# A change to a kernel

A Trainium2 kernel in Tile. Each change is traced through the code before it is run; then its result is given, and at the end why.

## The inputs

From the reference program:

~~~python
D_MODEL = 1024
BATCH = 1
SEQ = 256
DEPTH = 2
CHUNK = 64
N_EVEN = (DEPTH + 1) // 2
N_ODD = DEPTH // 2
EPS = 1e-6
NEG_INF = -1e30
FOX_HEADS = 8
FOX_HEAD_DIM = 64
FOX_WIDTH = FOX_HEADS * FOX_HEAD_DIM
Q_BLOCK = 2 * CHUNK
POOL_WINDOWS = (2, 4, 8, 16)
POOL_GROUPS = 4
POOL_GROUP_DIM = 128
POOL_WIDTH = POOL_GROUPS * POOL_GROUP_DIM
EVEN_IN_WIDTH = 3 * FOX_WIDTH + FOX_HEADS + POOL_WIDTH
EVEN_MIX_WIDTH = FOX_WIDTH + POOL_WIDTH
SSM_WIDTH = D_MODEL
SSM_GROUP = 16
SSM_GROUPS = SSM_WIDTH // SSM_GROUP
SSM_STATE = 64
DT_MIN = 1e-3
DT_MAX = 1e-1
D_FF = 2816
N_EXPERTS = 8
TOP_K = 2
kernel_name = "hybrid_fox_pool_s5_moe_trunk"
~~~

The reference program's inputs, by name, type and shape:

~~~text
x: float32 [1, 256, 1024]
even_mix_norm: float32 [1, 1024]
even_w_in: float32 [1, 1024, 2056]
even_b_forget: float32 [1, 8]
even_w_pool: float32 [1, 4, 128, 128]
even_pool_scale: float32 [1, 512]
even_w_out: float32 [1, 1024, 1024]
even_ffn_norm: float32 [1, 1024]
even_ffn_w1: float32 [1, 1024, 2816]
even_ffn_w3: float32 [1, 1024, 2816]
even_ffn_w2: float32 [1, 2816, 1024]
odd_mix_norm: float32 [1, 1024]
odd_w_in: float32 [1, 1024, 1024]
ssm_a_re: float32 [1, 64, 64]
ssm_a_im: float32 [1, 64, 64]
ssm_log_dt: float32 [1, 64]
ssm_b_re: float32 [1, 64, 64, 16]
ssm_b_im: float32 [1, 64, 64, 16]
ssm_c_re: float32 [1, 64, 16, 64]
ssm_c_im: float32 [1, 64, 16, 64]
ssm_d: float32 [1, 1024]
odd_w_glu_a: float32 [1, 1024, 1024]
odd_w_glu_b: float32 [1, 1024, 1024]
odd_moe_norm: float32 [1, 1024]
router_w: float32 [1, 1024, 8]
router_b: float32 [1, 8]
expert_w1: float32 [1, 8, 1024, 2816]
expert_w3: float32 [1, 8, 1024, 2816]
expert_w2: float32 [1, 8, 2816, 1024]
final_norm: float32 [1024]
~~~

## The kernel

This version passes the check below. Parts that the changes do not touch are left out, as marked.

~~~python
from contextlib import ExitStack
import concourse.bass as bass
from concourse import mybir
F32 = mybir.dt.float32
F32R = mybir.dt.float32r
BF16 = mybir.dt.bfloat16
I32 = mybir.dt.int32
U32 = mybir.dt.uint32
AF = mybir.ActivationFunctionType
OP = mybir.AluOpType
AX = mybir.AxisListType
PSUM = bass.MemoryType.PSUM
D = 1024
T = 256
KC = 8
DFF = 2816
NBLK = DFF // 256
NE = 8
EPS = 1e-6
NEG = -1e30
# ... lines 21 to 27 stand in the diff
    nc = tc.nc
    ve, sc, gp, pe = nc.vector, nc.scalar, nc.gpsimd, nc.tensor
    def ap(t, off, dims):
        return bass.AP(tensor=t.tensor, offset=t.offset + off, ap=dims)
    def f32(a):
        return a.bitcast(F32)
    def tpool(name, bufs=1, **kw):
        return tc.tile_pool(name=name, bufs=bufs, reuse_waits="tile", **kw)
    es = ExitStack()
    def pool(name, bufs=1, **kw):
        return es.enter_context(tpool(name, bufs, **kw))
    with es:
        const = pool("const")
        rawp = pool("raw", bufs=3)
        hip = pool("hi", bufs=6)
        ps_y = pool("psy", bufs=4, space=PSUM)
        ps_p = pool("psp", bufs=2, space=PSUM)
        ps_t = pool("pst", bufs=2, space=PSUM)
        def ytile():
            return ps_y.tile([128, 512], F32, name="y", tag="y")
        def ptile():
            return ps_p.tile([128, 512], F32, name="p", tag="p")
        def ttile():
            return ps_t.tile([128, 512], F32, name="t", tag="t")
        def after(*ins):
            e = ExitStack()
            for i in ins:
                e.enter_context(tc.issue_after(i.ins))
            return e
        ring = {"pools": [rawp] * 3, "i": 0}
        def raw_tile():
            p = ring["pools"][ring["i"] % len(ring["pools"])]
            ring["i"] += 1
            return p.tile([128, 2048], F32, name="raw", tag="raw")
        def load(w, i):
            r = raw_tile()
            nc.sync.dma_start(out=r, in_=ap(w, i * 128 * 2048, [[2048, 128], [1, 2048]]))
            return r
        ring2 = {"pools": [hip] * 6, "i": 0}
        class Halves:
            def __init__(self):
                self.a = []
# ... lines 70 to 73 left out
        def split(r, n=1):
            h, lo = Halves(), Halves()
            w = 1024 // n
            for k in range(2):
                p = ring2["pools"][ring2["i"] % len(ring2["pools"])]
                ring2["i"] += 1
                h.a.append(p.tile([128, 1024], F32R, name="hi", tag="hi"))
                lo.a.append(p.tile([128, 1024], F32R, name="lo", tag="lo"))
                for i in range(0, 1024, w):
                    c = slice(i, i + w)
                    d = slice(k * 1024 + i, k * 1024 + i + w)
                    sc.copy(h.a[k][:, c], r[:, d])
                    ve.tensor_sub(lo.a[k][:, c], r[:, d], f32(h.a[k][:, c]))
            return h, lo
        def mm3(o, lh, ll, rh, rl, start, stop):
            pe.matmul(o, lh, rh, start=start, stop=False)
            pe.matmul(o, lh, rl, start=False, stop=False)
            pe.matmul(o, ll, rh, start=False, stop=stop)
        xt = const.tile([128, 2, D], F32, name="xt")
        for tb in range(2):
            nc.sync.dma_start(out=xt[:, tb], in_=ap(x, tb * 128 * D, [[D, 128], [1, D]]))
        pk = const.tile([128, NPAR], F32, name="pk")
        nc.scalar.dma_start(out=pk, in_=ap(par, 0, [[NPAR, 128], [1, NPAR]]))
        gcol, bfg, prm = pk[:, 0:36], pk[:, 36:37], pk[:, 37:165].rearrange("p (a b) -> p a b", a=4)
# ... lines 98 to 100 left out
        ii = const.tile([128, 128], I32, name="ii")
        gp.iota(ii, pattern=[[1, 128]], base=0, channel_multiplier=-1)
        ident = const.tile([128, 128], F32, name="ident")
        iid = ve.tensor_scalar(ident, ii, 0.0, None, op0=OP.is_equal)
# ... lines 105 to 110 left out
        def keep_clock(n, *behind):
            with after(*behind):
                t = ttile()
                for _ in range(n):
                    pe.matmul(t[:, 0:128], ident, ident, start=True, stop=True)
        keep_clock(20)
        small = pool("small", bufs=1)
        def rms(src, junk):
# ... lines 119 to 122 left out
            i1 = ve.tensor_scalar(v, ssq, 1.0 / D, EPS, op0=OP.mult, op1=OP.add)
            r = small.tile([128, 2], F32, name="r", tag="r")
            return r, (i0, i1, gp.tensor_tensor(r, v, mhalf, op=OP.pow))
        def rms1(src, junk):
# ... lines 127 to 129 left out
            ve.tensor_scalar(v, ssq, 1.0 / D, EPS, op0=OP.mult, op1=OP.add)
            r = small.tile([128, 1], F32, name="r1", tag="r1")
            rms1.last = gp.tensor_tensor(r, v, mhalf[:, 0:1], op=OP.pow)
            return r
        def make_hT(src, gi, hh, hl, perm=False, tb_first=True, bank=ttile, parts=(0, 1)):
            for a in parts:
                for b in range(2):
                    t = bank()
                    blk = [(4 * b + k, a) for k in range(4)] if tb_first else \
                        [(4 * a + 2 * b + k // 2, k % 2) for k in range(4)]
                    for i, (kc, tb) in enumerate(blk):
                        pe.transpose(t[:, i * 128:(i + 1) * 128], src[:, tb, kc * 128:(kc + 1) * 128], ident)
                    w = 128 if tb_first else 256
                    low = []
                    for i in range(0, 512, w):
                        kc, tb = blk[i // 128]
                        g = gcol[:, gi * 8 + kc:gi * 8 + kc + 1]
                        sl = slice(tb * 128, tb * 128 + w)
# ... lines 148 to 152 left out
                        la = sc.activation(dh, s, AF.Copy, scale=g)
                        low.append((dl, s, g, f32(dh)))
                    for dl, s, g, dh in low:
                        last = la, ve.scalar_tensor_tensor(dl, s, g, dh, op0=OP.mult, op1=OP.subtract)
            return last
        mag = const.tile([128, 32], F32, name="mag")
        u = const.tile([128, 2, 32], F32, name="u")
        def s5_angles(q):
# ... lines 161 to 168 left out
            ve.tensor_scalar(kk, th_, 1.0 / (2 * PI), RND, op0=OP.mult, op1=OP.add)
            ve.tensor_scalar(kk, kk, RND, None, op0=OP.subtract)
            for cst in (6.28125, 0.0019350051879882812, 3.019916e-07):
                ve.scalar_tensor_tensor(th_, kk, -cst, th_, op0=OP.mult, op1=OP.add)
# ... lines 173 to 176 left out
            ve.scalar_tensor_tensor(th_, th_, -1.0, th_, op0=OP.mult, op1=OP.max)
            sc.activation(u[:, 0], th_, AF.Sin, scale=-1.0, bias=hpi)
        with ExitStack() as e0:
# ... lines 180 to 182 left out
            sel_i = a0.tile([128, 4, 8], I32, name="sel_i")
            gp.iota(sel_i, pattern=[[-32, 4], [-1, 8]], base=0, channel_multiplier=1)
            sel = a0.tile([128, 4, 8], F32, name="sel")
            ve.tensor_scalar(sel, sel_i, 0.0, None, op0=OP.is_equal)
            asel = a0.tile([128, 4], F32, name="asel")
            ve.tensor_reduce(asel, sel, axis=AX.X, op=OP.add)
# ... lines 189 to 191 left out
            ve.tensor_scalar(cneg, asel, -1.0, None, op0=OP.mult)
            msel = a0.tile([128, 8], F32, name="msel")
            ve.tensor_add(msel, sel[:, 1], sel[:, 3])
            nsel = a0.tile([128, 8], F32, name="nsel")
            ve.tensor_add(nsel, sel[:, 0], sel[:, 2])
# ... lines 197 to 201 left out
            ve.tensor_copy(identb, ident)
            cnt_i = a0.tile([128, 16], I32, name="cnt_i")
            gp.iota(cnt_i, pattern=[[1, 16]], base=1, channel_multiplier=0)
            invc = a0.tile([128, 4, 256], F32, name="invc")
            for g, w in enumerate((2, 4, 8, 16)):
                gp.memset(invc[:, g, 16:], 1.0 / w)
                ve.tensor_scalar(invc[:, g, 0:16], cnt_i, float(w), None, op0=OP.min)
# ... lines 209 to 213 left out
            xn = a0.tile([128, 2, D], F32, name="xn", tag="b8")
            with after(iid):
                for tb in range(2):
                    r0 = rms1(xt[:, tb], xn[:, tb])
                    xs_ = ve.tensor_scalar(xn[:, tb], xt[:, tb], r0, None, op0=OP.mult)
            h0h = a0.tile([128, KC, T], F32R, name="h0h")
            h0l = a0.tile([128, KC, T], F32R, name="h0l")
            la0 = make_hT(xn, 0, h0h, h0l, tb_first=False, bank=ytile)
            wfb = wfr.unsqueeze(2).to_broadcast([128, 8, 4, 8])
            with after(xs_):
                sc.copy(wfh[:, :, :, 0:8], wfb)
                ve.tensor_sub(wfl[:, :, :, 0:8], wfb, f32(wfh[:, :, :, 0:8]))
            def proj_T(i0):
                banks = None
                for s in range(2):
                    h, lo = split(load(wt, T_IN + i0 + s))
                    if banks is None:
                        banks = [ytile(), ytile()]
# ... lines 232 to 299 left out
            for s in range(2):
                h, lo = split(load(wt, T_IN + 6 + s))
# ... lines 302 to 379 left out
            for nb in range(2):
                ob = None
                for s in (1, 0):
                    h, lo = split(load(wt, T_OUT + 2 * nb + s))
# ... lines 384 to 394 left out
        gu = [None]
        def ffn_in(A, hh, hl, ntb, rs, ru):
            gs = []
            for tb in range(ntb):
                p = ptile()
                sl = slice(tb * 128, tb * 128 + 128)
                for s in range(2):
                    h, lo = A[s]
                    for k in range(4):
                        kc = 4 * s + k
                        mm3(p, hh[:, kc, sl], hl[:, kc, sl], h[:, k * 512:(k + 1) * 512],
                            lo[:, k * 512:(k + 1) * 512], kc == 0, kc == 7)
                g1 = gu[0].tile([128, 256], F32, name="g1", tag="g1")
                sc.activation(g1, p[:, 0:256], AF.Silu, scale=rs[:, tb:tb + 1])
                ve.scalar_tensor_tensor(g1, p[:, 256:512], ru[:, tb:tb + 1], g1, op0=OP.mult, op1=OP.mult)
                gs.append(g1)
            return gs
        def ffn_T(gs):
            ntb = len(gs)
            w = 128 * ntb
            t = ttile()
            v = t[:, 0:2 * w].rearrange("p (f t) -> p f t", f=2)
            for f in range(2):
                for tb in range(ntb):
                    i0 = pe.transpose(v[:, f, tb * 128:(tb + 1) * 128], gs[tb][:, f * 128:(f + 1) * 128], ident)
            th = gu[0].tile([128, 2, w], F32R, name="th", tag=f"th{ntb}", bufs=2)
            tl = gu[0].tile([128, 2, w], F32R, name="tl", tag=f"tl{ntb}", bufs=2)
            ffn_T.last = i0, sc.copy(th, v), ve.tensor_sub(tl, v, f32(th[:]))
            return th, tl
        def ffn_out(ys, th, tl, B, first, last, fs=(0, 1), tbs=None):
            h, lo = B
            n = len(ys)
            if n == 1 and last:
                for nb in range(2):
                    for f in range(2):
                        c = f * D + nb * 512
                        mm3(ys[0][nb], th[:, f], tl[:, f], h[:, c:c + 512], lo[:, c:c + 512], first and f == 0, f == 1)
                return
            for f, tb in ([(f, tb) for tb in tbs or range(n) for f in fs] if last else
                          [(f, tb) for f in fs for tb in tbs or range(n)]):
                sl = slice(tb * 128, tb * 128 + 128)
                for nb in range(2):
                    c = f * D + nb * 512
                    mm3(ys[tb][nb], th[:, f, sl], tl[:, f, sl], h[:, c:c + 512], lo[:, c:c + 512],
                        first and f == 0, last and f == 1)
# ... lines 440 to 462 left out
        with ExitStack() as e1:
# ... lines 464 to 467 left out
            la = make_hT(xt, 1, h1h, h1l)
# ... lines 469 to 481 left out
            def prep():
                with ExitStack() as e2:
# ... lines 484 to 603 left out
                    tab = pool("tab", 1, side="right")
                    rc = tab.tile([128, 32, 64], F32, name="rc", tag="t0")
                    rs_ = tab.tile([128, 32, 64], F32, name="rs_", tag="t1")
                    U = tab.tile([128, 32, 2, 32], F32, name="U", tag="t2")
# ... lines 608 to 623 left out
            ys = None
            prev = None
            for b in range(NBLK):
                with after(*((rsq, rv) if b == 1 else ())):
                    A = [split(load(wt, T_FFN + 3 * b + s)) for s in range(2)]
                gs = ffn_in(A, h1h, h1l, 2, r1, r1)
                if ys is None:
                    ys = [[ytile(), ytile()] for _ in range(2)]
                if prev is not None:
                    B = split(load(wt, T_FFN + 3 * b - 1))
                    if b == NBLK - 1:
                        ffn_out(ys, *prev, B, False, False, (0,))
                        nxt = ffn_T(gs)
                        ffn_out(ys, *prev, B, False, False, (1,))
                    else:
                        ffn_out(ys, *prev, B, b == 1, False)
                        nxt = ffn_T(gs)
                else:
                    nxt = ffn_T(gs)
                prev = nxt
# ... lines 644 to 652 left out
            def add(tb):
# ... lines 654 to 656 left out
            B = split(load(wt, T_FFN + 3 * NBLK - 1))
# ... lines 658 to 664 left out
            la = make_hT(xt, 2, h2h, h2l, perm=True, parts=(0,))
            ffn_out(ys, *prev, B, False, True, (1,), (1,))
            add(1)
            la = make_hT(xt, 2, h2h, h2l, perm=True, parts=(1,))
        tab, rc, rs_, U = tabs
# ... lines 670 to 674 left out
        def s5_in(gI):
# ... lines 676 to 690 left out
            sb_ = rs_[:, P4].unsqueeze(1).to_broadcast([128, 2, 4, 64])
            t1 = f3a.tile([128, 2, 4, 64], F32, name="t1", tag="t1")
            t2 = f3a.tile([128, 2, 4, 64], F32, name="t2", tag="t2")
            ve.tensor_mul(t1, ev, cb_)
            ve.tensor_mul(t2, ev, sb_)
            ep = f3a.tile([128, 2, 256], F32, name="ep", tag="ep")
            gp.tensor_add(ep[:, 0].rearrange("p (a c) -> p a c", a=4), t1[:, 0], t2[:, 1])
            ve.tensor_sub(ep[:, 1].rearrange("p (a c) -> p a c", a=4), t1[:, 1], t2[:, 0])
            dv = dc.rearrange("p a c -> p (a c)")
            for i in range(2):
                ve.tensor_tensor_scan(ep[:, i], dv, ep[:, i], 0.0, op0=OP.mult, op1=OP.add)
            zv = ep.rearrange("p i (a c) -> p i a c", a=4)
            t3 = f3a.tile([128, 2, 4, 64], F32, name="t3", tag="t1")
            t4 = f3a.tile([128, 2, 4, 64], F32, name="t4", tag="t2")
# ... lines 705 to 711 left out
        with e5:
            identp = f4.tile([128, 4, 32], F32, name="identp")
            ve.tensor_copy(identp, ident.rearrange("p (c j) -> p j c", j=4))
            uu = f4.tile([128, 2, D], F32, name="uu")
            with after(*la):
                r2, _ = rms(xt, uu[:, 0])
# ... lines 718 to 720 left out
            for nb in range(2):
                W = W0
                if nb:
                    with after(*la):
                        W = [split(load(wt, T_ODD + 2 * nb + s)) for s in range(2)]
                ub = [ytile(), ytile()]
                for tb in range(2):
                    sl = slice(tb * 128, tb * 128 + 128)
                    for s in range(2):
                        h, lo = W[s]
                        for k in range(4):
                            kc = 4 * s + k
                            mm3(ub[tb], h2h[:, kc, sl], h2l[:, kc, sl], h[:, k * 512:(k + 1) * 512],
                                lo[:, k * 512:(k + 1) * 512], kc == 0, kc == 7)
                    if nb == 1:
                        ins.append(s5_in(tb))
                if nb == 0:
                    t = ttile()
                    pe.matmul(t[:, 0:2], identp.rearrange("p a b -> p (a b)"), r2, start=True, stop=True)
                    ve.tensor_copy(r2p, t[:, 0:2])
                for tb in range(2):
                    o = uu[:, tb, nb * 512:nb * 512 + 512]
                    sc.activation(o, ub[tb], AF.Copy, scale=r2p[:, tb:tb + 1])
                    ve.transpose(U[:, nb * 16:nb * 16 + 16, tb], o.rearrange("p (a c) -> p a c", c=32))
        gpool = e8.enter_context(tpool("gpool", 1, side="right"))
        gh = gpool.tile([128, KC, T], F32R, name="gh")
        gl = gpool.tile([128, KC, T], F32R, name="gl")
        with ExitStack() as e4:
            f3 = e4.enter_context(tpool("f3", 1))
            def s5_mm(gI, um, xs):
                P4 = slice(4 * gI, 4 * gI + 4)
                w3 = (f3 if gI % 2 else f3a).tile([128, 8, 4, 2, 16], F32, name="w3", tag="w3", bufs=1)
                for g2 in range(2):
                    sc.activation(w3[:, :, :, g2], Wu[:, P4, :, 1:5].rearrange("p a i j h -> p (a i) j h"), AF.Copy,
                                  scale=cm[:, g2:g2 + 1])
                yb = ttile()
# ... lines 757 to 763 left out
                gg = f3.tile([64, 4, 4, 32], F32, name="gg", tag="gg", bufs=2)
# ... lines 765 to 767 left out
            def s5_T(gI, gg):
                t = ttile()
                for j in range(4):
                    pe.transpose(t[:, j * 64:(j + 1) * 64], gg[:, j].rearrange("p a n -> p (a n)"), ident[0:64, 0:64])
# ... lines 772 to 774 left out
                sc.copy(hv, tv)
                ve.tensor_sub(lv, tv, f32(hv))
            def glu(bk, W, kc, tb=(0, 1)):
                h, lo = W
                k = kc % 4
                for b in tb:
                    sl = slice(b * 128, b * 128 + 128)
                    mm3(bk[b], gh[:, kc, sl], gl[:, kc, sl], h[:, k * 512:(k + 1) * 512],
                        lo[:, k * 512:(k + 1) * 512], kc == 0, kc == 7)
            def glu_out(bk, nb, sgp):
                for tb in range(2):
# ... lines 786 to 788 left out
                    o = xt[:, tb, nb * 512:nb * 512 + 512]
                    ve.tensor_add(o, o, sg)
            def glu0(kc):
                if kc % 4 == 0:
                    glu0.W = [split(load(wt, T_GLU + 2 * wi + kc // 4)) for wi in range(2)]
                if kc == 0:
                    glu0.bk = [[ytile(), ytile()] for _ in range(2)]
                for wi in range(2):
                    glu(glu0.bk[wi], glu0.W[wi], kc)
            for gI in range(8):
                if gI + 1 >= len(ins) and gI < 7:
                    ins.append(s5_in(gI + 1))
# ... lines 801 to 808 left out
        raw2 = pool("raw2", bufs=NR2)
        ring["pools"] = [rawp] * 3 + [raw2] * NR2
        ring["i"] = 0
        hi2 = pool("hi2", bufs=NH2) if NH2 else None
        ring2["pools"] = [hip] * 6 + [hi2] * NH2
        ring2["i"] = 0
        rt = pool("rt")
        upp = rt.tile([128, 128], BF16, name="upp")
        ve.tensor_scalar(upp, ii, 0.0, None, op0=OP.is_gt)
        onb = rt.tile([128, 128], BF16, name="onb")
        ve.memset(onb, 1.0)
        rw = rt.tile([128, KC, NE], F32, name="rw")
        for kc in range(KC):
            ve.tensor_scalar(rw[:, kc], rw0[:, kc], gcol[:, 24 + kc:25 + kc], None, op0=OP.mult)
        ssq = rt.tile([128, 5], F32, name="ssq")
        v = rt.tile([128, 2], F32, name="v")
        r3 = rt.tile([128, 2], F32, name="r3")
        lps = [ptile(), ptile()]
        e9 = ExitStack()
        rq = e9.enter_context(tpool("rq", 1))
        ioSi = rq.tile([128, 128], I32, name="ioSi", tag="sq")
        gp.iota(ioSi, pattern=[[1, 128]], base=0, channel_multiplier=0)
        ioS = rt.tile([128, 128], F32, name="ioS")
        ve.tensor_copy(ioS, ioSi)
        def route_T(tb, c0, n, i):
            src = xt[:, tb, c0 * 128:(c0 + n) * 128]
            t = ttile()
            for k in range(n):
                pe.transpose(t[:, k * 128:(k + 1) * 128], src[:, k * 128:(k + 1) * 128], ident)
            hT = rq.tile([128, 4, 128], F32, name="hT", tag="hT", bufs=2)
            ve.tensor_copy(hT[:, 0:n], t[:, 0:n * 128].rearrange("p (k t) -> p k t", k=n))
            junk = rq.tile([128, 512], BF16, name="sq", tag="sq")
            sc.activation(junk[:, 0:n * 128], src, AF.Square, accum_out=ssq[:, i:i + 1])
            return hT
        def route_mm(tb, c0, n, hT):
            for k in range(n):
                i = pe.matmul(lps[tb][:, 0:NE], hT[:, k], rw[:, c0 + k], start=c0 + k == 0, stop=c0 + k == KC - 1)
            return i
        xh = tab.tile([128, 2, D], F32R, name="xh", tag="t0")
        xl = tab.tile([128, 2, D], F32R, name="xl", tag="t1")
        def xsplit(e, tb, c0):
            cs = slice(c0 * 128, c0 * 128 + 512)
            sc.copy(xh[:, tb, cs], xt[:, tb, cs])
            e.tensor_sub(xl[:, tb, cs], xt[:, tb, cs], f32(xh[:, tb, cs]))
        def ssum(o, i, n, add):
            ve.scalar_tensor_tensor(o, ssq[:, i:i + n], 1.0 / D, add, op0=OP.mult, op1=OP.add)
        bk = [[ytile(), ytile()] for _ in range(2)]
        for s in range(2):
            W = split(load(wt, T_GLU + 4 + s))
            for tb in range(2):
                for k in range(4):
                    glu(bk[0], W, 4 * s + k, (tb,))
        for tb in range(2):
# ... lines 862 to 864 left out
        W = [split(load(wt, T_GLU + 6 + s)) for s in range(2)]
        for tb in range(2):
            xsplit(ve, tb, 0)
        for tb in range(2):
            sg = rq.tile([128, 512], F32, name="sg", tag=f"sg{tb}")
            isg = sc.activation(sg, bk[0][tb], AF.Sigmoid)
            if tb:
                with after(isg):
                    preload(AF.Exp)
            for kc in range(8):
                glu(bk[1], W[kc // 4], kc, (tb,))
                if tb and kc == 4:
                    hT0 = route_T(0, 4, 4, 2)
            for h in range(tb + 1):
                w = 512 // (tb + 1)
                cs = slice(h * w, h * w + w)
                ve.tensor_mul(sg[:, cs], bk[1][tb][:, cs], sg[:, cs])
                o = xt[:, tb, 512 + h * w:512 + h * w + w]
                ve.tensor_add(o, o, sg[:, cs])
        ir0 = route_mm(0, 4, 4, hT0)
        ssum(v[:, 0:1], 2, 1, v[:, 0:1])
        gp.tensor_tensor(r3[:, 0:1], v[:, 0:1], mhalf[:, 0:1], op=OP.pow)
        keep_clock(KW[3], ir0)
        for h in range(2):
            hT1 = route_T(1, 4 + 2 * h, 2, 3 + h)
            ssum(v[:, 1:2], 3 + h, 1, v[:, 1:2])
            irm = route_mm(1, 4 + 2 * h, 2, hT1)
        keep_clock(KW[0], irm)
        rpow = gp.tensor_tensor(r3[:, 1:2], v[:, 1:2], mhalf[:, 0:1], op=OP.pow)
        xsplit(gp, 0, 4)
        with after(rpow):
            xsplit(gp, 1, 4)
# ... lines 897 to 902 stand in the diff
        m8 = f6.tile([128, 2, 8], F32, name="m8")
        oh = f6.tile([128, 2, 2, NE], F32, name="oh")
        mskb = f6.tile([128, 2, NE], BF16, name="mskb")
        big = f6.tile([128, 2, NE], F32, name="big")
        for tb in range(2):
            ve.scalar_tensor_tensor(lg[:, tb], lps[tb][:, 0:NE], r3[:, tb:tb + 1], rb,
                                    op0=OP.mult, op1=OP.add)
            ve.max(m8[:, tb], lg[:, tb])
            i8 = f6.tile([128, 8], U32, name=f"i8{tb}")
            ve.max_index(i8, m8[:, tb], lg[:, tb])
            idf = f6.tile([128, 2], F32, name=f"idf{tb}")
            ve.tensor_copy(idf, i8[:, 0:2])
            for k in range(2):
                ve.tensor_scalar(oh[:, tb, k], ioS[:, 0:NE], idf[:, k:k + 1], None, op0=OP.is_equal)
            ve.tensor_add(mskb[:, tb], oh[:, tb, 0], oh[:, tb, 1])
            ve.tensor_scalar(big[:, tb], mskb[:, tb], -1000.0, 1000.0, op0=OP.mult, op1=OP.add)
        t = ttile()
        pe.matmul(t[:, 0:8], upp, mskb[:, 0], start=True, stop=True)
        irm = pe.matmul(t[:, 8:16], onb, mskb[:, 0], start=True, stop=False)
        pe.matmul(t[:, 8:16], upp, mskb[:, 1], start=False, stop=True)
        pe.matmul(t[:, 16:24], onb, mskb[:, 0], start=True, stop=False)
        irm2 = pe.matmul(t[:, 16:24], onb, mskb[:, 1], start=False, stop=True)
        keep_clock(KW[1], irm)
# ... lines 926 to 936 stand in the diff
            gexp = sc.activation(gt[:, :, 1], gt[:, :, 1], AF.Exp)
            with after(gexp):
                preload(AF.Silu)
            ve.tensor_scalar(gt[:, :, 0], gt[:, :, 1], 1.0, None, op0=OP.add)
            ve.reciprocal(gt[:, :, 0], gt[:, :, 0])
            ve.tensor_mul(gt[:, :, 1], gt[:, :, 1], gt[:, :, 0])
            for tb in range(2):
                comb = rg[:, tb, 1:]
# ... lines 945 to 1004 stand in the diff
                pe.transpose(t[:, tb * 128:(tb + 1) * 128], f32(P[:, tb]), ident)
            sc.copy(PT.rearrange("p a b -> p (a b)"), t[:, 0:256])
# ... lines 1007 to 1020 stand in the diff
            oo = raw_tile().rearrange("p (a b) -> p a b", a=2)
            junk = raw_tile()
            def norm():
                fs = small.tile([128, 2, 2], F32, name="fs", tag="fs")
                fr = small.tile([128, 2], F32, name="fr", tag="fr")
                ve.memset(fr, EPS)
                def part(tb, nb):
                    sc.activation(junk[:, 0:512], xt[:, tb, nb * 512:nb * 512 + 512], AF.Square,
                                  accum_out=fs[:, tb, nb:nb + 1])
                    r = fr[:, tb:tb + 1]
                    ve.scalar_tensor_tensor(r, fs[:, tb, nb:nb + 1], 1.0 / D, r, op0=OP.mult, op1=OP.add)
                    if nb:
                        gp.tensor_tensor(r, r, mhalf[:, 0:1], op=OP.pow)
                def gain(tb, nb):
                    cs = slice(nb * 512, nb * 512 + 512)
                    ve.tensor_mul(oo[:, tb, cs], xt[:, tb, cs], fnb[:, cs])
                def store(tb):
                    for nb in range(2):
                        o = oo[:, tb, nb * 512:nb * 512 + 512]
                        r = fr[:, tb:tb + 1]
                        if nb:
                            sc.activation(o, o, AF.Copy, scale=r)
                        else:
                            ve.tensor_scalar(o, o, r, None, op0=OP.mult)
                        nc.sync.dma_start(out=ap(out, tb * 128 * D + nb * 512, [[D, 128], [1, 512]]), in_=o)
                for nb in range(2):
                    for tb in (0, 1):
                        part(tb, nb)
                for tb in (0, 1):
                    for nb in range(2):
# ... lines 1051 to 1122 stand in the diff
    import numpy as np
    a = {k: np.asarray(v) for k, v in a.items()}
    def cols(w):
        return w.reshape(2, 4, 128, 512).transpose(0, 2, 1, 3).reshape(2, 128, 2048)
    def pairs(w1, w3, w2):
        n = w1.shape[0]
        t = np.empty((n, NBLK, 3, 128, 2048), w1.dtype)
        v = t[:, :, 0:2].reshape(n, NBLK, 2, 128, 4, 2, 256)
        for i, w in enumerate((w1, w3)):
            v[:, :, :, :, :, i] = w.reshape(n, 2, 4, 128, NBLK, 256).transpose(0, 4, 1, 3, 2, 5)
        t[:, :, 0:2] = v.reshape(n, NBLK, 2, 128, 2048)
        t[:, :, 2] = w2.reshape(n, NBLK, 2, 128, D).transpose(0, 1, 3, 2, 4).reshape(n, NBLK, 128, 2048)
        return t.reshape(n * NBLK * 3, 128, 2048)
    w_in, w_out, w_odd = a["even_w_in"][0], a["even_w_out"][0], a["odd_w_in"][0]
    ga, gb = a["odd_w_glu_a"][0], a["odd_w_glu_b"][0]
    halves = (slice(0, 512), slice(512, 1024))
# ... lines 1139 to 1144 left out
    we = pairs(a["expert_w1"][0], a["expert_w3"][0], a["expert_w2"][0])
    par = np.zeros((128, NPAR), np.float32)
    par[:, 0:36] = np.concatenate([a[k].reshape(-1, 128) for k in (
        "even_mix_norm", "even_ffn_norm", "odd_mix_norm", "odd_moe_norm", "even_pool_scale")]).T
    par[:, 36].reshape(4, 32)[:, 0:8] = a["even_b_forget"]
    par[:, 37:69] = a["ssm_a_re"].reshape(32, 128).T
    par[:, 69:101] = a["ssm_a_im"].reshape(32, 128).T
    par[:, 101:133] = np.repeat(a["ssm_log_dt"].reshape(32, 2), 64, axis=1).T
    par[:, 133:165] = np.tile(a["ssm_d"].reshape(32, 32).T, (4, 1))
# ... lines 1154 to 1157 left out
    for i, k in enumerate(("ssm_c_re", "ssm_c_im")):
        cb[:, i] = a[k].reshape(32, 2, 16, 64).transpose(1, 3, 0, 2).reshape(128, 32, 16)
    for i, k in enumerate(("ssm_b_re", "ssm_b_im")):
        cb[:, 2 + i] = a[k].reshape(32, 128, 16).transpose(1, 0, 2)
    return {"x": a["x"], "par": par, "cb": cb, "w_pool": a["even_w_pool"], "wt": wt, "we": we,
            "final_norm": a["final_norm"]}
def kernel(**inputs):
# ... lines 1165 to 1171 left out
    for name in _INS:
        a = _np.ascontiguousarray(packed[name])
        arrays[f"in_{name}_dram"] = a
        args.append(nc.dram_tensor(f"in_{name}_dram", a.shape, mybir.dt.from_np(a.dtype), kind="ExternalInput").ap())
    o = nc.dram_tensor("out_0_dram", (1, T, D), F32, kind="ExternalOutput").ap()
# ... lines 1177 to 1180 left out
~~~

## The check

Each version is built for the chip and then run in the instruction-level simulator with its race detector on. The run must end, and the outputs must be finite and agree with the reference within bounds. A version can fail by a data race, a semaphore race, a deadlock, NaN or inf, wrong values, a read of memory that it has not written, or a refusal by the build. The simulator fills memory that was never written with NaN and refuses most reads of bytes that still belong to an earlier tile. Tile gives a tile its slot at its first write; tiles of one tag take their slots in the order in which the code first writes them, while other ready work may be reordered; a deadlock over slots is found when the kernel is built. The race detector takes semaphore waits and drains, with what follows from them, as order. Queue order serves between TensorE's matmuls and transposes, except in the row-tile case below; on another engine it does not order a compute instruction's write after an earlier compute instruction's read, whatever the distance. It also counts as data races, when nothing orders them, two engines on one PSUM bank and 32-partition quadrant, reads included; two matmuls from different row tiles of one tiling mode into one bank and quadrant; and two Pool instructions in which different Q7 cores both read or both write the same 16 partitions, the cores being counted from each operand's start partition. A wait on an engine's compute instruction covers its earlier compute instructions. Most reads of SBUF or PSUM bytes last written under another tensor's name are refused, padding included.

## Change 1, to the kernel above

~~~diff
--- before.py
+++ after.py
@@ -21,7 +21,8 @@
 PI = 3.141592653589793
 RND = 12582912.0
 NPAR = 301
-NR2, NH2 = 8, 1
+NR2, NH2 = 7, 1
+NF = 4
 T_IN, T_OUT, T_FFN, T_ODD, T_GLU = 0, 8, 12, 45, 49
 KW = (4, 2, 2, 3)
 def trunk_kernel(tc, x, par, cb, w_pool, wt, we, final_norm, out):
@@ -897,6 +898,7 @@
         e9.close()
         e8.close()
         moe2 = pool("moe2", bufs=2)
+        fastp = pool("fastp")
         gu[0] = pool("gu2")
         f6 = rt
         lg = f6.tile([128, 2, NE], F32, name="lg")
@@ -926,11 +928,10 @@
         keep_clock(KW[2], irm2)
         rank = rt.tile([128, 2, NE], F32, name="rank")
         ve.tensor_add(rank, big, t[:, 0:16].rearrange("p (a b) -> p a b", a=2))
-        cmx = f6.tile([128, NE + 1], F32, name="cmx")
-        sc.copy(cmx[:, 0:NE], t[:, 16:24])
+        cmx = f6.tile([128, NE], F32, name="cmx")
+        sc.copy(cmx, t[:, 16:24])
         rg = rt.tile([128, 2, 1 + NE], F32, name="rg")
         ve.tensor_copy(rg[:, :, 0], r3)
-        cnts = rt.tile([128, NE + 1], I32, name="cnts")
         def gates():
             gt = f6.tile([128, 2, 2], F32, name="gt")
             ve.tensor_sub(gt[:, :, 1], m8[:, :, 1], m8[:, :, 0])
@@ -945,60 +946,154 @@
                 ve.tensor_scalar(comb, oh[:, tb, 0], gt[:, tb, 0:1], None, op0=OP.mult)
                 ve.scalar_tensor_tensor(comb, oh[:, tb, 1], gt[:, tb, 1:2], comb, op0=OP.mult, op1=OP.add)
                 ve.tensor_scalar(comb, comb, r3[:, tb:tb + 1], None, op0=OP.mult)
-            ve.tensor_reduce(cmx[:, NE:], cmx[:, 0:NE], axis=AX.X, op=OP.max)
-            ve.tensor_copy(cnts, cmx)
+            ve.tensor_copy(rgp[:, :, 0], r3)
+        order = [0]
+        for i in range(NE - 1):
+            order.append(i // 2 + 1 if i % 2 == 0 else NE - 1 - i // 2)
+        order = [p for p in order if not NF or p <= NE - 1]
+        def room(p):
+            return 64 if 0 < p <= NF else 128
+        rankp = rt.tile([128, 2, NE], F32, name="rankp")
+        rgp = rt.tile([128, 2, 1 + NE], F32, name="rgp")
+        permi = rt.tile([128, NE], I32, name="permi")
+        over = rt.tile([128, NE + 1], I32, name="over")
+        def by_count():
+            N = NE - 1
+            key = f6.tile([128, N], F32, name="key")
+            io1 = ioS[:, 1:NE]
+            ve.scalar_tensor_tensor(key, cmx[:, 1:NE], 8.0, io1, op0=OP.mult, op1=OP.add)
+            less = f6.tile([128, N, N], F32, name="less")
+            ve.tensor_tensor(less, key.unsqueeze(1).to_broadcast([128, N, N]),
+                             key.unsqueeze(2).to_broadcast([128, N, N]), op=OP.is_lt)
+            pos = f6.tile([128, N], F32, name="pos")
+            ve.tensor_reduce(pos, less, axis=AX.X, op=OP.add)
+            sel = f6.tile([128, N, N], F32, name="selp")
+            ve.tensor_tensor(sel, ioS[:, 0:N].unsqueeze(2).to_broadcast([128, N, N]),
+                             pos.unsqueeze(1).to_broadcast([128, N, N]), op=OP.is_equal)
+            tmp = f6.tile([128, N, N], F32, name="tmpp")
+            num = f6.tile([128, 2, NE], F32, name="num")
+            for i, s in enumerate((io1, cmx[:, 1:NE])):
+                ve.tensor_tensor(tmp, sel, s.unsqueeze(1).to_broadcast([128, N, N]), op=OP.mult)
+                ve.tensor_reduce(num[:, i, 1:NE], tmp, axis=AX.X, op=OP.add)
+            ve.tensor_copy(permi[:, 1:NE], num[:, 0, 1:NE])
+            for tb in range(2):
+                for s, d in ((rank[:, tb, 1:NE], rankp[:, tb, 1:NE]), (rg[:, tb, 2:], rgp[:, tb, 2:])):
+                    ve.tensor_tensor(tmp, sel, s.unsqueeze(1).to_broadcast([128, N, N]), op=OP.mult)
+                    ve.tensor_reduce(d, tmp, axis=AX.X, op=OP.add)
+            ve.tensor_copy(num[:, 1, 0:1], cmx[:, 0:1])
+            ov = f6.tile([128, NE + 1], F32, name="ov")
+            for c0, c1 in ((0, 1), (1, 1 + NF), (1 + NF, NE)):
+                if c1 > c0:
+                    ve.tensor_scalar(ov[:, c0:c1], num[:, 1, c0:c1], -float(room(c0)), 0.0, op0=OP.add, op1=OP.max)
+            ve.tensor_reduce(ov[:, NE:], ov[:, 0:NE], axis=AX.X, op=OP.max)
+            ve.tensor_copy(over, ov)
+        we4 = we.rearrange("(e i) p f -> e i p f", e=NE)
+        class Weights:
+            def __init__(self, p):
+                self.p = p
+                if p:
+                    self.r = nc.values_load(permi[0:1, p:p + 1], engines=[mybir.EngineType.SP], min_val=0, max_val=NE - 1,
+                                            skip_runtime_bounds_check_because="the number of an expert")
+            def load(self, i):
+                if self.p == 0:
+                    return load(we, i)
+                r = raw_tile()
+                nc.sync.dma_start(out=r, in_=we4[bass.ds(self.r, 1), i].rearrange("a p f -> (a p) f"))
+                return r
         class Kc:
             def __init__(self, r):
                 self.r = r
             def __getitem__(self, i):
                 _, kc, sl = i
                 return self.r[kc // 2][:, kc % 2, sl]
-        class Rows:
-            def __init__(self, es, g):
-                n = len(es)
-                self.es, self.w = es, 128 * n
-                self.P = moe2.tile([128, 2, 256], F32R, name="P", tag="P")
-                for i, e in enumerate(es):
+        def gather_mm(t, P, w, kcs):
+            kv = []
+            for k, kc in enumerate(kcs):
+                v = t[:, k * w:k * w + w]
+                o = v if len(P.shape) == 3 else v.rearrange("p (e s) -> p e s", s=64)
+                for i, x_ in enumerate((xh, xl)):
                     for tb in range(2):
-                        ve.tensor_scalar(self.P[:, tb, i * 128:i * 128 + 128], ioS, float(128 * g),
-                                         rank[:, tb, e:e + 1], op0=OP.add, op1=OP.is_equal)
+                        pe.matmul(o, x_[:, tb, kc * 128:kc * 128 + 128], P[:, tb],
+                                  start=i + tb == 0, stop=i + tb == 2)
+                kv.append((kc, gcol[:, 24 + kc:25 + kc], v))
+            return kv
+        class Slow:
+            def __init__(self, p, off=0):
+                self.p, self.w = p, Weights(p)
+                rk = rankp if p else rank
+                self.P = moe2.tile([128, 2, 128], F32R, name="P", tag="P")
+                for tb in range(2):
+                    ve.tensor_scalar(self.P[:, tb], ioS, float(off), rk[:, tb, p:p + 1], op0=OP.add, op1=OP.is_equal)
+                self.rs = moe2.tile([128, 2], F32, name="rs", tag="rs")
+                self.x = [moe2.tile([128, 2, 2, 128], F32R, name="gx", tag=f"gx{j}") for j in range(4)]
                 self.todo = []
-                self.rs = moe2.tile([128, 2, 2], F32, name="rs", tag="rs")
-                self.x = [moe2.tile([128, 2, 2, 256], F32R, name="gx", tag=f"gx{j}", bufs=1) for j in range(4)]
+            def mm(self, j, t):
+                self.todo.append(gather_mm(t, self.P, 128, range(4 * j, 4 * j + 4)))
+            def evac(self):
+                kv = self.todo.pop(0)
+                for kc, gcl, v in kv:
+                    la = sc.activation(self.x[kc // 2][:, 0, kc % 2], v, AF.Copy, scale=gcl)
+                for kc, gcl, v in kv:
+                    self.last = la, ve.scalar_tensor_tensor(self.x[kc // 2][:, 1, kc % 2], v, gcl,
+                                                            f32(self.x[kc // 2][:, 0, kc % 2]), op0=OP.mult, op1=OP.subtract)
             def scale(self, t):
-                for i, e in enumerate(self.es):
+                rgx = rgp if self.p else rg
+                for tb in range(2):
+                    pe.matmul(t[:, 0:2], f32(self.P[:, tb]), rgx[:, tb, 0:2 + self.p:1 + self.p],
+                              start=tb == 0, stop=tb == 1)
+                ve.tensor_copy(self.rs, t[:, 0:2])
+                self.hi, self.lo = (Kc([x[:, i] for x in self.x]) for i in range(2))
+        class Fast:
+            def __init__(self):
+                self.P = fastp.tile([128, 2, NF, 2, 64], F32R, name="PF")
+                for i in range(NF):
                     for tb in range(2):
-                        pe.matmul(t[:, 2 * i:2 * i + 2], f32(self.P[:, tb, i * 128:i * 128 + 128]),
-                                  rg[:, tb, 0:2 + e:1 + e], start=tb == 0, stop=tb == 1)
-                n = len(self.es)
-                ve.tensor_copy(self.rs[:, 0:n], t[:, 0:2 * n].rearrange("p (a b) -> p a b", a=n))
+                        ve.tensor_scalar(self.P[:, tb, i], ioS[:, 0:64].unsqueeze(1).to_broadcast([128, 2, 64]),
+                                         rankp[:, tb, 1 + i:2 + i], None, op0=OP.is_equal)
+                self.x = fastp.tile([128, KC, NF * 64], F32, name="xf")
+                self.rs = fastp.tile([128, NF, 2], F32, name="rsf")
             def bank(self, j, t):
-                self.mm(j, t)
-                self.evac()
-            def mm(self, j, t):
-                kv = []
-                for k in range(2):
-                    kc = 2 * j + k
-                    v = t[:, k * 256:k * 256 + self.w]
-                    for i, x_ in enumerate((xh, xl)):
-                        for tb in range(2):
-                            pe.matmul(v, x_[:, tb, kc * 128:kc * 128 + 128], self.P[:, tb, 0:self.w],
-                                      start=i + tb == 0, stop=i + tb == 2)
-                    kv.append((kc, gcol[:, 24 + kc:25 + kc], v))
-                self.todo.append((j, kv))
-            def evac(self):
-                j, kv = self.todo.pop(0)
-                for kc, gcl, v in kv:
-                    la = sc.activation(self.x[j][:, 0, kc % 2, 0:self.w], v, AF.Copy, scale=gcl)
-                for kc, gcl, v in kv:
-                    self.last = la, ve.scalar_tensor_tensor(self.x[j][:, 1, kc % 2, 0:self.w], v, gcl,
-                                                            f32(self.x[j][:, 0, kc % 2, 0:self.w]), op0=OP.mult, op1=OP.subtract)
-            def of(self, e):
-                i = self.es.index(e)
-                c = slice(i * 128, i * 128 + 128)
-                rows = [[x[:, p, :, c] for x in self.x] for p in range(2)]
-                return self.P[:, :, c], *[Kc(r) for r in rows], self.rs[:, i]
-        def scatter(e, P, ys, acc, first, last):
+                for kc, gcl, v in gather_mm(t, self.P[:, :, :, 0], NF * 64, range(2 * j, 2 * j + 2)):
+                    if j % 2:
+                        ve.tensor_scalar(self.x[:, kc], v, gcl, None, op0=OP.mult)
+                    else:
+                        sc.activation(self.x[:, kc], v, AF.Copy, scale=gcl)
+            def scale(self, t):
+                for i in range(NF):
+                    for tb in range(2):
+                        pe.matmul(t[:, 2 * i:2 * i + 2], f32(self.P[:, tb, i]).rearrange("p a b -> p (a b)"),
+                                  rgp[:, tb, 0:3 + i:2 + i], start=tb == 0, stop=tb == 1)
+                ve.tensor_copy(self.rs, t[:, 0:2 * NF].rearrange("p (a b) -> p a b", a=NF))
+        def fast_in(A, F, i):
+            p = ptile()
+            for s in range(2):
+                v = A[s].rearrange("p (k w f) -> p k w f", k=4, w=2)
+                for k in range(4):
+                    kc = 4 * s + k
+                    for h in range(2):
+                        pe.matmul(p[64 * h:64 * h + 64, 0:256].rearrange("p (w f) -> p w f", w=2),
+                                  F.x[:, kc, i * 64:i * 64 + 64], v[:, k, :, h * 128:h * 128 + 128],
+                                  start=kc == 0, stop=kc == 7)
+            g1 = gu[0].tile([128, 256], F32, name="g1", tag="g1")[:, 0:128]
+            sc.activation(g1, p[:, 0:128], AF.Silu, scale=F.rs[:, i, 0:1])
+            ve.scalar_tensor_tensor(g1, p[:, 128:256], F.rs[:, i, 1:2], g1, op0=OP.mult, op1=OP.mult)
+            return g1
+        def fast_T(g1):
+            t = ttile()
+            pe.transpose(t[:, 0:128], g1, ident)
+            h = gu[0].tile([128, 128], F32, name="hT", tag="hT", bufs=2)
+            sc.copy(h, t[:, 0:128])
+            return h
+        def fast_out(y, h, B, first, last):
+            for f in range(2):
+                for nb in range(2):
+                    c = f * D + nb * 512
+                    pe.matmul(y[64 * nb:64 * nb + 64], h[:, f * 64:f * 64 + 64], B[:, c:c + 512],
+                              start=first and f == 0, stop=last and f == 1)
+        def to_tokens(o, tb, nb, last):
+            xo = xt[:, tb, nb * 512:nb * 512 + 512]
+            ve.tensor_add(xo, xo, o)
+        def scatter(P, ys, acc, first, last):
             t = ttile()
             PT = moe2.tile([128, 2, 128], F32R, name="PT", tag="PT", bufs=1)
             for tb in range(2):
@@ -1007,14 +1102,30 @@
             yy = tab.tile([128, 2, 2, 512], F32R, name="yhl", tag="t2")
             for nb in range(2):
                 yhl = yy[:, nb]
-                sc.copy(yhl[:, 0], ys[0][nb])
-                ve.tensor_sub(yhl[:, 1], ys[0][nb], f32(yhl[:, 0]))
+                sc.copy(yhl[:, 0], ys[nb])
+                ve.tensor_sub(yhl[:, 1], ys[nb], f32(yhl[:, 0]))
                 for o, tb, i, j in ((acc[nb], 0, first, last), (ttile(), 1, True, True)):
                     pe.matmul(o, PT[:, tb], yhl[:, 0], start=i, stop=False)
                     pe.matmul(o, PT[:, tb], yhl[:, 1], start=False, stop=j)
                 for tb, o in ((0, acc[nb]), (1, o))[1 - last:]:
-                    xo = xt[:, tb, nb * 512:nb * 512 + 512]
-                    ve.tensor_add(xo, xo, o)
+                    to_tokens(o, tb, nb, last)
+        def scatter_fast(P, y, acc, first, last):
+            t = ttile()
+            PT = fastp.tile([128, 2, 128], F32, name="PTf")
+            for tb in range(2):
+                pe.transpose(t[:, tb * 128:(tb + 1) * 128], f32(P[:, tb]).rearrange("p a b -> p (a b)"), ident)
+            sc.copy(PT.rearrange("p a b -> p (a b)"), t[:, 0:256])
+            yf = fastp.tile([128, 512], F32, name="yf")
+            sc.copy(yf[:, 0:256], y[:, 0:256])
+            ve.tensor_copy(yf[:, 256:512], y[:, 256:512])
+            o1 = [ttile(), ttile()]
+            for tb, os, i, j in ((0, acc, first, last), (1, o1, True, True)):
+                for nb in range(2):
+                    r = slice(64 * nb, 64 * nb + 64)
+                    pe.matmul(os[nb], PT[r, tb], yf[r], start=i, stop=j)
+            for tb, os in ((0, acc), (1, o1))[1 - last:]:
+                for nb in range(2):
+                    to_tokens(os[nb], tb, nb, last)
         def final():
             fnb = raw_tile()[:, 0:D]
             nc.sync.dma_start(out=fnb, in_=ap(final_norm, 0, [[0, 128], [1, D]]))
@@ -1051,72 +1162,86 @@
                         gain(tb, nb)
                     store(tb)
             return norm
-        def gather(es, g):
-            R = Rows(es, g)
-            if not g:
-                gates()
-            for j in range(4):
-                R.bank(j, (ttile, ptile)[j % 2]())
+        def gathered(R):
+            for j in range(2):
+                R.mm(j, (ttile, ptile)[j]())
+            R.evac()
+            R.evac()
             R.scale(ttile())
             return R
-        def experts(R, rest, g):
-            gate = {} if g else {(0, 1): R.last}
-            elist = R.es + sum(rest, [])
+        def gathered_fast():
+            F = Fast()
+            for j in range(4):
+                F.bank(j, (ttile, ptile)[j % 2]())
+            F.scale(ttile())
+            return F
+        def experts(todo, R, off=0):
+            gate = {} if off else {(0, 1): R.last}
             acc = [ytile(), ytile()]
+            F = None
+            prev = None
             def tail(st, B=None):
-                e, b, th, tl, ys, P = st
-                last = b == NBLK - 1
-                with after(*gate.get((e, b + 1), ())):
-                    B = B or split(load(we, (e * NBLK + b) * 3 + 2))
-                ffn_out(ys, th, tl, B, b == 0, last)
-                if last:
-                    scatter(e, P, ys, acc, e == elist[0], e == elist[-1])
-            prev = None
-            ys = None
-            for e in elist:
-                P, rh, rl, rs = R.of(e)
-                N = None
-                more = rest if e == R.es[-1] else []
+                n, b, h, ys, R, W = st
+                p = todo[n]
+                first, last = n == 0, n == len(todo) - 1
+                end = b == NBLK - 1
+                fast = room(p) == 64 and not off
+                if B is None:
+                    B = W.load(b * 3 + 2)
+                if fast:
+                    fast_out(ys[0], h, B, b == 0, end)
+                    if end:
+                        scatter_fast(R.P[:, :, p - 1], ys[0], acc, first, last)
+                else:
+                    if not isinstance(B, tuple):
+                        with after(*gate.get((n, b + 1), ())):
+                            B = split(B)
+                    ffn_out([ys], *h, B, b == 0, end)
+                    if end:
+                        scatter(R.P, ys, acc, first, last)
+            for n, p in enumerate(todo):
+                fast = room(p) == 64 and not off
+                W = Weights(p) if fast else R.w
+                nxt = None
                 for b in range(NBLK):
-                    A = [split(load(we, (e * NBLK + b) * 3))]
-                    with after(*gate.get((e, b), ())):
-                        A.append(split(load(we, (e * NBLK + b) * 3 + 1)))
-                    if b == NBLK - 1 and more:
-                        N = Rows(more[0], g)
-                        rest = rest[1:]
-                        N.mm(0, ttile())
-                        N.mm(1, ttile())
-                    gs = ffn_in(A, rh, rl, 1, rs[:, 0:1], rs[:, 1:2])
-                    if N:
-                        N.evac()
-                        N.evac()
+                    A = [W.load(b * 3)]
+                    if not fast:
+                        A[0] = split(A[0])
+                    A.append(W.load(b * 3 + 1))
+                    if not fast:
+                        with after(*gate.get((n, b), ())):
+                            A[1] = split(A[1])
+                    gs = fast_in(A, F, p - 1) if fast else ffn_in(A, R.hi, R.lo, 1, R.rs[:, 0:1], R.rs[:, 1:2])
                     if prev is not None:
                         tail(prev)
                     if b == 0:
-                        ys = [[ytile(), ytile()]]
-                    prev = (e, b, *ffn_T(gs), ys, P)
-                    if N:
-                        N.bank(2, ptile())
-                        N.bank(3, ptile())
-                        N.scale(ttile())
-                        tail(prev)
-                        prev = None
-                        R = N
-            if g:
+                        ys = [ytile()] if fast else [ytile(), ytile()]
+                    prev = (n, b, fast_T(gs) if fast else ffn_T(gs), ys, F if fast else R, W)
+                    if n == 0 and b == 1 and not off:
+                        by_count()
+                    if b == NBLK - 2 and n + 1 < len(todo):
+                        if room(todo[n + 1]) == 64:
+                            F = F or gathered_fast()
+                        else:
+                            nxt = gathered(Slow(todo[n + 1]))
+                R = nxt
+            if off:
                 tail(prev)
             else:
-                B = split(load(we, (e * NBLK + b) * 3 + 2))
+                B = prev[5].load((NBLK - 1) * 3 + 2)
                 norm = final()
                 tail(prev, B)
                 norm()
-        experts(gather([0, 1], 0), [[2, 3], [4, 5], [6, 7]], 0)
+        R0 = Slow(0)
+        gates()
+        experts(order, gathered(R0))
         def count(i):
-            return nc.values_load(cnts[0:1, i:i + 1], min_val=0, max_val=T,
-                                  skip_runtime_bounds_check_because="a count of T tokens")
-        with tc.If(count(NE) > 128):
-            for e in range(NE):
-                with tc.If(count(e) > 128):
-                    experts(gather([e], 1), [], 1)
+            return nc.values_load(over[0:1, i:i + 1], min_val=0, max_val=T,
+                                  skip_runtime_bounds_check_because="a count of T tokens at most")
+        with tc.If(count(NE) > 0):
+            for p in order:
+                with tc.If(count(p) > 0):
+                    experts([p], gathered(Slow(p, room(p))), room(p))
             final()()
 _INS = ["x", "par", "cb", "w_pool", "wt", "we", "final_norm"]
 def pack(a):
~~~

### Trace

1. Hunks in order.
 - Constants: `NR2` 8→7, new `NF = 4`.
 - New pool `fastp`, bufs 1, opened beside `moe2`.
 - `cmx` loses a column and `cnts` goes.
 - `gates` also fills `rgp[:, :, 0]`.
 - New `order`, `room`, `by_count`; tiles `rankp`, `rgp`, `permi`, `over` and scratch in `rt`.
 - `Weights` loads an expert by an SP register.
 - `Rows` becomes `Slow` (128 slots, `gx` now two slots per tag) and `Fast` (4 × 64 slots, fp32).
 - `fast_in`, `fast_T`, `fast_out`, `scatter_fast` are new: 64-column and 64-row matmuls, tags `hT`, `PTf`, `yf`.
 - `experts` and the overflow branch are rewritten over `order`.

2. Order and sort. The loop appends 1,7,2,6,3,5,4, so `order` = 0,1,7,2,6,3,5,4; rooms are 128,64,128,64,128,64,128,64. `less[a,b] = key[b] < key[a]`, so `pos` counts smaller keys; `cmx*8 + index` makes the keys distinct. `sel[j,s] = (j == pos[s])` is a permutation, and the masked sums are exact on small integers. `rg[:, tb, 2:]` is experts 1..7, landing in `rgp[:, tb, 2:]`. Does anything read `rankp[..., 0]`, `permi[:, 0]` or `rgp[:, :, 1]`, which are unwritten? `rk = rankp if p else rank` and `0:2 + self.p:1 + self.p` (indices 0 and p+1, p ≥ 1) avoid them. That closes.

3. Overflow. Position 4 is the fourth smallest of seven, so at least four experts have its count or more; with 512 assignments it is at most 128. `Slow(p, 64)` covers ranks 64..191 and a room of 128 covers 128..255. `over` is filled in all nine columns. With `off` set, `fast` is False everywhere, and a one-entry `todo` has first = last = True, so `to_tokens` runs for both token blocks. Coverage is complete.

4. Dynamic weights. `by_count()` is emitted at n = 0, b = 1; the first `Weights(p)` with p > 0 comes after the eleven blocks of n = 0. `we4` is [8, 33, 128, 2048] and i runs 0..32, with the register between 1 and 7. The register load and the DMA are both on SP. Can SP wait on something behind itself? `permi` needs only router results, not a later load. No cycle there.

5. Fast projections. `p[64 * h:64 * h + 64, 0:256]` takes K = 128, M = 64, N = 256. Do the two `start` flags in one bank clear each other? The Trainium skill's PSUM page gives the zero region as bank × written quadrants; rows 0–63 and 64–127 are separate quadrants, so the groups are independent. Both use the full row height, so they differ only in column tile. Partition 64h+s then holds slot s, feature half h; after the transpose `h[:, f * 64:f * 64 + 64]` is half f, matching `f * D` in the `w2` packing. `rsf` uses the duplicated 64-slot selector, so both partition halves carry the scales. The values agree.

6. `scatter_fast`. `PT[r, tb]`, `yf[r]` with r at 0 or 64 are row tiles. Do both write one bank? nb = 0 goes to `os[0]` and nb = 1 to `os[1]`, separate tiles and so separate banks. The slow scatter uses all 128 rows, another tiling mode. `t`, `o1[0]`, `o1[1]` share two slots: `o1[1]` takes the slot of `t` after `sc.copy(PT...)`, which precedes it, so no cycle. `sc.copy(yf[:, 0:256], ...)` and `ve.tensor_copy(yf[:, 256:512], ...)` read one bank of `y` from two engines; both are accesses of one tensor, and Tile serialises two engines on one bank of a tensor. Closed.

7. PSUM count. `psy` has 4: `acc` 2, plus 2 (slow) or 1 (fast). At b = 0, `tail(prev)` scatters the old `ys` before `ytile()` is written. `ptile` and `ttile` users evacuate in turn. It fits.

8. Does SBUF hold the new pools? `NR2` gives back 8192 bytes, and the growth must be set against it, per partition:
 - `fastp`: PF 2·4·2·64·4 = 4096, xf 8·256·4 = 8192, rsf 32, PTf 1024, yf 2048: 15392.
 - `gu2`: `hT` two slots of 512: +1024.
 - `rt`: rankp, rgp, permi, over, key, less, pos, selp, tmpp, num, ov, less `cnts` and a piece of `cmx`: about +1000.
 - `moe2`: P was 2·2048 and is 2·1024; gx was 4·4096·1 and is 4·2048·2, unchanged: −2048.
 - Net: 15392 + 1024 + 1000 − 2048 − 8192 ≈ +7200.

9. The total is large, so the printed tiles live in the expert phase are added, after the change:
 - const: xt 8192, pk 1204, ii 512, ident 512, mag 128, u 256: 10804.
 - raw 3·8192 = 24576; raw2 7·8192 = 57344.
 - hi: tags `hi` and `lo`, 6·4096 each: 49152; hi2 8192.
 - tab: t0, t1, t2 at 8192: 24576.
 - moe2: P 2048, rs 64, gx 16384, PT 1024: 19520.
 - fastp 15392.
 - gu2: g1 1024, th1 2048, tl1 2048, hT 1024: 6144.
 - rt: about 3200 (upp, onb, rw at 256, ioS 512, the rest small, plus the new scratch).
 - Sum ≈ 218900, before hidden small tiles.

10. The Trainium skill's SBUF page gives about 208 KiB usable after the 16 KiB descriptor scratch. The same sum before the change is about 211700, which fits with about 1.2 KiB to spare. After it the sum is about 5.9 KB over. Can a pool be gone by then? `tab` is used by `xh`, `xl` and `yhl`; `raw2`, `hi2`, `hip`, `rawp` and `rt` come from `pool`, which enters `es`; only e8 and e9 close, and neither is in the sum. The lines that create `nc` (1165 to 1171) are left out; a smaller scratch set there would raise the limit, and no printed line shows one.

11. Weighing. Routing, layouts, row tiles and registers close. The space sum does not: one raw slot returned against about 15.4 KB of `fastp` and other growth puts the expert phase over the stated limit. Such a refusal would come at the build, ahead of any run. The remaining doubt is the real limit, set in omitted lines. Forecast: the build finds no space for the pools.

Verdict before the run: the build refuses it (chance of passing: 42 in 100).

### Result

The version was refused by the build.

~~~text
ValueError: Not enough space for pool "fastp" with 15.03125 kb per partition, max_allocated=0 in MemoryType.SB. There was 14.78125 kb per partition left
  Pool allocated at kernel.py:39
  line 1303, in kernel: trunk_kernel(tc, *args, o)
  line 40, in trunk_kernel: with es:
~~~

## Trying a fix

Steps 8 to 11 found this fault. `fastp` asks 15.03125 kb, step 8's 15392 bytes, with 14.78125 left: 256 bytes short. Step 9's sum suggests `gu2`, 6144 bytes and opened later, is still unplaced; about 6400 bytes are needed. One `raw2` slot gives 8192 and keeps every fast tile.

~~~diff
--- before.py
+++ after.py
@@ -22,5 +22,5 @@
 RND = 12582912.0
 NPAR = 301
-NR2, NH2 = 7, 1
+NR2, NH2 = 6, 1
 NF = 4
 T_IN, T_OUT, T_FFN, T_ODD, T_GLU = 0, 8, 12, 45, 49
~~~

With `NR2` at 6, 23328 bytes remain before `fastp`, against 21536 for `fastp` and `gu2`: 1792 to spare. The weight ring keeps nine slots. A block holds two or three loads and `final` takes three more, so no slot cycle is expected. The risk is what the refusal hid: the register-indexed loads, the 64-row matmuls and their bank order, and the overflow branch, none of which has run yet. Chance of passing: 77 in 100.

The patched version passed the check.

The pass confirms that one more `raw2` slot returned makes room for `fastp` and `gu2`. It does not settle the 6400 bytes, since 8192 covers the bare 256 too, nor whether the overflow branch was taken; the patched version was not run on a chip. The patch cures the fault and keeps every fast tile. It gives up prefetch depth: nine raw slots instead of ten. `NH2` 1→0 would also free 8192 bytes.

## Why change 1 failed

The rule is the limit on SBUF bytes per partition: all pools open together must fit. The refusal states it, and the Trainium skill's SBUF page puts the usable space at about 208 KiB. Before the change there was no `fastp`, and by step 10's sum about 1.2 KiB was spare with `NR2` at 8.

That `gu2` is not yet counted in the space left rests on a sum. The tiles of step 9 without `fastp` and `gu2` come to about 197364, which leaves about 15400 of about 212800, near the 15136 that the build reports. The tiles of `small` and unprinted ones can hold most of the difference.

On a chip. The build refuses this version, so no program exists and nothing reaches a chip.

The trace in hindsight. The forecast was right, by the right cause. Steps 8 to 10 decided it. The 15392 bytes of `fastp` match the message exactly, and the total of 218900, about 6 KB over, recounts. One false detail is in step 10: "only e8 and e9 close". The stacks e0, e1, e2, e4 and e5 are closed too; none of the summed pools is printed as theirs. Step 10 left the real limit open, since lines 1165 to 1171 are left out, and steps 9 and 10 left hidden small tiles out of the sum. Step 9 also misses printed tiles: `r`, `r1`, `fs` and `fr` of the pool `small`, which stays open; they are far too small to change the verdict. The message settles that the space does not suffice and fits a limit of about 208 KiB. The patched version, which differs only in `NR2`, shows no failure from the sort, register loads, row tiles or PSUM use that steps 2 to 7 closed.

To carry over. When a change adds or enlarges a pool, even if it gives back a ring slot, add up every live pool per partition in bytes, including pools opened later and still open with it, against the usable SBUF. Look also at whether short-lived scratch can share a tag that already has space.
